# A change to a kernel

A Trainium2 kernel in raw Bass. Each change is traced through the code before it is run; then its result is given, and at the end why.

## The inputs

From the reference program:

~~~python
D_MODEL = 1024
BATCH = 1
SEQ = 256
DEPTH = 1
CHUNK = 64
Q_BLOCK = 128
SB_HEAD_DIM = 64
SB_HEADS = (D_MODEL // 2) // SB_HEAD_DIM
SB_WIDTH = SB_HEADS * SB_HEAD_DIM
GLA_HEADS = 4
GLA_DV = (D_MODEL // 2) // GLA_HEADS
GLA_DK = GLA_DV // 2
GLA_VWIDTH = GLA_HEADS * GLA_DV
GLA_KWIDTH = GLA_HEADS * GLA_DK
GLA_GATE_RANK = 16
GLA_TAU = 16.0
MIX_WIDTH = SB_WIDTH + GLA_VWIDTH
D_FF = 2816
CONV_WIDTH = 3
N_MOD = 6
EPS = 1e-6
IN_SPLITS = (SB_WIDTH, SB_WIDTH, SB_WIDTH,
             GLA_KWIDTH, GLA_KWIDTH, GLA_VWIDTH,
             GLA_VWIDTH, GLA_GATE_RANK)
IN_WIDTH = sum(IN_SPLITS)
DEPTH_2 = 2
N_A = DEPTH_2 // 2
N_B = DEPTH_2 - N_A
N_MEM = 256
HEAD_DIM = 64
RWKV_HEADS = 12
RWKV_DIM = RWKV_HEADS * HEAD_DIM
MEM_HEADS = 4
MEM_DIM = MEM_HEADS * HEAD_DIM
MIX_WIDTH_2 = RWKV_DIM + MEM_DIM
DECAY_LORA = 64
AAA_LORA = 64
MV_LORA = 32
GATE_LORA = 128
RWKV_IN = 3 * RWKV_DIM + DECAY_LORA + AAA_LORA + GATE_LORA
A_IN = RWKV_IN + MEM_DIM
MLA_HEADS = 12
def setup_inputs(seed=0):
    out = dict(first_inputs(seed))
    for name, value in second_inputs(seed + 1).items():
        if name != "x":
            out[name + "_2"] = value
    return out
def setup_inputs(seed=0):
    import zlib
    import numpy as np
    out = dict(_drawn_inputs(seed))
    spreads = {}
    factors = {'g_gla_out': 4.715,
     'g_norm2': 2.838,
     'b_conv': 5.502,
     'mem_norm_g_2': 8.0,
     'a_decay_up_2': 3.223,
     'a_lnx_g_2': 5.925,
     'a_lnx_b_2': 4.498,
     'a_norm2_g_2': 3.463,
     'kv_norm_g_2': 8.0,
     'kv_latent_g_2': 8.0,
     'b_norm1_g_2': 8.0,
     'b_q_norm_g_2': 8.0,
     'b_norm2_g_2': 4.748,
     'final_norm_g_2': 2.854}
    for name, (base, spread) in spreads.items():
        noise = np.random.default_rng([zlib.crc32(name.encode()), seed]).standard_normal(out[name].shape)
        drawn = base * np.exp(spread * noise) if base else spread * noise
        out[name] = __import__('jax').numpy.asarray(drawn.astype(out[name].dtype))
    for name, factor in factors.items():
        out[name] = (out[name] * factor).astype(out[name].dtype)
    return out
~~~

## The kernel

This version passes the check below. Parts that the changes do not touch are left out, as marked.

~~~python
import itertools
import math
from contextlib import ExitStack
import numpy as np
import concourse.bass as bass
from concourse import mybir
F = mybir.dt.float32
R = mybir.dt.float32r
I32 = mybir.dt.int32
ALU = mybir.AluOpType
ACT = mybir.ActivationFunctionType
AX = mybir.AxisListType.X
P = 128
T = 256
# ... lines 15 to 17 left out
NSPLIT = 3
# ... lines 19 to 50 left out
def constants():
# ... lines 52 to 72 left out
    half = 16
    inv = (np.float32(10000.0) ** (-np.arange(half, dtype=np.float32) / np.float32(half))).astype(np.float32)
# ... lines 75 to 112 left out
class Sig:
    def __init__(self, sem, step=1):
        self.sem, self.step, self.now, self.value, self.final = sem, step, 0, {}, False
    def tick(self, key):
        self.now += self.step
        assert self.value.setdefault(key, self.now) == self.now, key
        return self.sem, self.step
    def at(self, key):
        return self.sem, self.value[key] if self.final else self.value.get(key, 1)
# ... lines 122 to 131 left out
MUL, ADD, SUB, MAX, MIN = ALU.mult, ALU.add, ALU.subtract, ALU.max, ALU.min
def build(nc, A, outs):
    ctx = ExitStack()
    with ctx:
        sigs = []
        def sig(name, step=1):
            s = Sig(ctx.enter_context(nc.semaphore(name)), step)
            sigs.append(s)
            return s
        def sb(name, shape, dt=F, scope=ctx, side=None):
            return scope.enter_context(nc.sbuf_tensor(name, shape, dt, side=side))
        d_par, d_con0, d_con, d_x = (sig(f"landed_{n}", 16) for n in ("par", "con0", "con", "x"))
        d_mem, d_wfg = [sig(f"landed_mem{i}", 16) for i in range(4)], sig("landed_wfg", 16)
        d_mkv0 = [sig(f"landed_mkv0_{i}", 16) for i in range(4)]
        d_mkv = [sig(f"landed_mkv{i}", 16) for i in range(1, 4)]
        d_up, d_pos, d_out = (sig(f"landed_{n}", 16) for n in ("up", "pos", "out"))
        d_raw = [sig(f"landed_raw{i}", 16) for i in range(NRAW)]
        hi_made, lo_made = sig("w_hi_made"), sig("w_lo_made")
        chunk_done = sig("chunk_multiplied")
        mkv_done = sig("memory_chunk_multiplied")
        ada_done = sig("ada_chunk_scaled")
        evac_a, evac_v = sig("evacuated_by_act"), sig("evacuated_by_dve")
        h_hi_made, h_lo_made = sig("h_hi_made"), sig("h_lo_made")
        x_made = sig("x_made")
        sq_a, sq_v = sig("square_by_act"), sig("square_added_by_dve")
        rs_p, rs_a = sig("mean_by_pe"), sig("rs_by_act")
        ub_v = sig("scaled_by_dve")
        misc_pool, misc_a, misc_v = sig("const_by_pool"), sig("const_by_act"), sig("const_by_dve")
        ada_p = sig("ada_summed_by_pe")
        mod_v, mod_a = sig("mod_by_dve"), sig("mod_by_act")
        sb_p, sb_a, sb_v = sig("stick_by_pe"), sig("stick_by_act"), sig("stick_by_dve")
# ... lines 163 to 169 stand in the diff
        at_p, at_a, at_v = sig("att_by_pe"), sig("att_by_act"), sig("att_by_dve")
        b_p, b_a, b_v = sig("mla_by_pe"), sig("mla_by_act"), sig("mla_by_dve")
        rope_a, rope_v = sig("rope_by_act"), sig("rope_by_dve")
        vec = sb("vec", [P, NVEC])
        con = sb("con", [P, NCON])
        raw = [sb(f"raw{i}", [P, SLOT]) for i in range(NRAW)]
        sb("pad_low", [P, 32])
        split = []
        for i, n in enumerate((0, 0, 0, 32, 32, 0)):
            if n:
                sb(f"pad_w{i}", [P, n])
            split.append(sb(f"whi{i}" if i < NSPLIT else f"wlo{i - NSPLIT}", [P, SLOT], R))
        hi_s, lo_s = split[0:NSPLIT], split[NSPLIT:2 * NSPLIT]
        X = sb("X", [P, 8, T])
# ... lines 184 to 188 left out
        h_hi = sb("h_hi", [P, 8, T], R, hx, "right")
        h_lo = sb("h_lo", [P, 8, T], R, hx, "right")
        ub = sb("ub", [P, 8, T])
        rs_t = sb("rs_t", [P, T])
        ssb = sb("ssb", [P, 3, T])
        adac = sb("adac", [P, 2, 2, P])
        masks = sb("masks", [P, 7, P], R)
# ... lines 196 to 208 left out
        bank = [two_banks[i // 2][:, 512 * (i % 2):512 * (i % 2) + 512] for i in range(8)]
# ... lines 210 to 217 left out
        def v2(b, n=2):
            return b[:, :].rearrange("p (a t) -> p a t", a=n)
# ... lines 220 to 225 left out
        def sp_chunk(sp, n):
            name, i = order[n]
            w = CHUNKS[name][1]
            if n >= NRAW:
                m = n - NRAW
                if order[m][0] == "ada":
                    sp.wait_ge(*ada_done.at(order[m][1]))
                else:
                    sp.wait_ge(*lo_made.at(split_k[order[m]]))
            sp.dma_start(raw[n % NRAW][:, 0:w], A[name][i]).then_inc(*d_raw[n % NRAW].tick(n))
# ... lines 236 to 241 left out
        def act_split(act, k):
# ... lines 243 to 249 left out
            if order[n] in ROTARY:
                for to, of in TWICE:
                    x = act.activation(by_128(hi_s[k % NSPLIT])[:, :, to], by_96(raw[n % NRAW])[:, :, of], ACT.Copy)
# ... lines 253 to 255 left out
        def dve_split(dve, k):
# ... lines 257 to 262 left out
            if order[n] in ROTARY:
                for to, of in TWICE:
                    x = dve.tensor_tensor(by_128(lo_s[s])[:, :, to], by_96(raw[n % NRAW])[:, :, of],
# ... lines 266 to 270 left out
        def pe_chunk(pe, name, i, b, xhi, xlo, nk, m=P, per=2, tok_major=False, first=None,
                     by_tile=(), run=8, beside=None):
            k = split_k[name, i]
            hi, lo = hi_s[k % NSPLIT], lo_s[k % NSPLIT]
# ... lines 275 to 277 left out
            if by_tile:
                for o, (n, kt) in enumerate(by_tile):
                    a, x = (lo if n == 1 else hi), (xlo if n == 2 else xhi)
# ... lines 281 to 284 left out
                    for j in range(n_j):
                        sp = o == len(by_tile) - 1 and j == n_j - 1
                        i_ = pe.matmul(b[0:m, j * T:(j + 1) * T], a[:, kt * step + j * m:kt * step + j * m + m],
                                       x[:, kt, :], start=o == 0 and j == 0, stop=sp)
                        if sp:
# ... lines 290 to 293 left out
            for n, (a, x) in enumerate(((hi, xhi), (lo, xhi), (hi, xlo))):
# ... lines 295 to 311 left out
                for j in range(n_j):
                    for kt in range(nk):
                        if first is not None and j == 0 and n != 1:
                            first(pe, n, kt)
                        st = n == 0 and j == 0 and kt == 0
                        sp = n == 2 and j == n_j - 1 and kt == nk - 1
# ... lines 318 to 329 left out
        def done_at(name, i):
            return chunk_done.at(split_k[name, i])
# ... lines 332 to 339 left out
        def dve_square(dve, tag, kt):
            if 1 <= kt <= 6:
# ... lines 342 to 344 left out
                dve.tensor_tensor(ssb[:, 0, :], ssb[:, 0, :], ssb[:, 1, :], ADD).then_inc(*sq_v.tick((tag, kt)))
        def x2_buffer(j):
            return ub[:, j, :]
        def act_square_x2(act, kt):
# ... lines 349 to 351 left out
            act.activation(x2_buffer(j), X[:, kt, :], ACT.Square, scale=V("g_final", kt)).then_inc(*sq_a.tick(("x2", kt)))
        def dve_square_x2(dve, kt):
            if 1 <= kt <= 6:
# ... lines 355 to 357 left out
                dve.tensor_tensor(x2_buffer(0), x2_buffer(0), x2_buffer(1), ADD).then_inc(*sq_v.tick(("x2", kt)))
# ... lines 359 to 382 left out
        def dve_scale(dve, tag, kt, src, gains, rs):
            dve.scalar_tensor_tensor(out=ub[:, kt, :], in0=src[:, kt, :], scalar=gains[:, kt:kt + 1], in1=rs,
                                     op0=MUL, op1=MUL).then_inc(*ub_v.tick((tag, kt)))
        def act_shift(act, tag, shift):
            for kt in range(8):
                act.wait_ge(*ub_v.at((tag, kt)))
# ... lines 389 to 457 left out
        def dve_ada(dve, i):
# ... lines 459 to 488 left out
            dve.tensor_tensor(z[0], z[0], z[1], ADD).then_inc(*ada_done.tick(i))
# ... lines 490 to 499 left out
        def dve_mod(dve, o, n, plus, key):
# ... lines 501 to 505 left out
            x.then_inc(*mod_v.tick(key))
# ... lines 507 to 518 left out
        def dve_square8(dve, tag):
            q = squares[tag]
            dve.wait_ge(*sq_a.at((tag, 1)))
            dve.tensor_tensor(q[:, 0:4, :], q[:, 0:4, :], q[:, 4:8, :], ADD).then_inc(*sq_v.tick((tag, 0)))
            dve.wait_ge(*sq_v.at((tag, 0)))
            dve.tensor_tensor(q[:, 0:2, :], q[:, 0:2, :], q[:, 2:4, :], ADD).then_inc(*sq_v.tick((tag, 1)))
# ... lines 525 to 536 left out
        def pe_mkv(pe, c):
            w, b = mkv_w[c], bank[c % 2]
            if c == 0:
                turns = [(j, 2 * part + kt) for part in range(4) for j in range(2) for kt in range(2)]
            else:
                pe.wait_ge(*d_mkv[c - 1].at(0))
                turns = itertools.product(range(2), range(8))
# ... lines 544 to 560 left out
        def act_evac1(act, c):
            name, i = ONE[c]
            b = bank[c % 2]
            if name == "w_in" and i >= 10:
                g = gg[:, 2 * (i - 10):2 * (i - 10) + 2, :]
                act.wait_ge(*done_one(c))
                act.activation(g, v2(b), ACT.Exp, scale=-1.0).then_inc(*evac_a.tick((name, i, "exp")))
# ... lines 568 to 570 left out
                act.activation(g, g, ACT.Exp, scale=-1.0).then_inc(*evac_a.tick((name, i, "sig")))
# ... lines 572 to 592 left out
            act.activation(to, v2(b), ACT.Copy, scale=scale).then_inc(*evac_a.tick((name, i)))
        def dve_evac1(dve, c):
# ... lines 595 to 599 left out
            if name[:3] == "mkv":
                dve.wait_ge(*rs_a.at("mem"))
                to = mkA if name == "mkv_a" else mkB
                dve.tensor_tensor(to[:, :, :], v2(b), bc(rs_m, 2, T), MUL).then_inc(*evac_v.tick((name, i)))
            elif name == "w_gf":
                dve.tensor_copy(gf, b[0:16, 0:T]).then_inc(*evac_v.tick((name, i)))
            elif i == 7:
                dve.tensor_copy(gk[:, :, :], v2(b)).then_inc(*evac_v.tick((name, i)))
            else:
                g = gg[:, 2 * (i - 10):2 * (i - 10) + 2, :]
                dve.wait_ge(*evac_a.at((name, i, "sig")))
                dve.tensor_tensor(g, v2(b), g, MUL).then_inc(*evac_v.tick((name, i)))
# ... lines 612 to 656 left out
        def dve_z(dve, p):
            s = p % NW
            dve.wait_ge(*sb_a.at(("ln", p)))
            dve.scalar_tensor_tensor(out=sW[s][:, :, :], in0=zpair(p), scalar=0.0, in1=sW[s][:, :, :], op0=MAX,
                                     op1=ADD).then_inc(*sb_v.tick(("max", p)))
# ... lines 662 to 694 left out
        def dve_gate(dve):
            dve.wait_ge(*gla_p.at("gate"))
            for j in range(2):
                dve.tensor_scalar(g1[:, j, :], GA[:, j * T:j * T + T], V("b_fg2", j), None,
                                  ADD).then_inc(*gla_v.tick(("bias", j)))
# ... lines 700 to 709 left out
        def dve_scan(dve):
# ... lines 711 to 715 left out
            dve.tensor_tensor_scan(g2f, rmask[:, 0:512], g1f, 0.0, MUL, ADD).then_inc(*gla_v.tick("cum"))
# ... lines 717 to 751 left out
        def dve_kv(dve, p):
# ... lines 753 to 755 left out
            for c in range(4):
                src = (GA, GB)[c % 2][:, (c // 2) * 256:(c // 2) * 256 + 256]
                if c == 0:
                    dve.tensor_copy(S1[:, p, 0, :], src).then_inc(*gla_v.tick(("S", p, 0)))
                else:
                    dve.wait_ge(*gla_v.at(("S", p, c - 1)))
                    dve.scalar_tensor_tensor(out=S1[:, p, c, :], in0=S1[:, p, c - 1, :],
                                             scalar=gdec[:, p * 4 + c:p * 4 + c + 1], in1=src, op0=MUL,
                                             op1=ADD).then_inc(*gla_v.tick(("S", p, c)))
# ... lines 765 to 775 left out
        def dve_go(dve, par):
            dve.wait_ge(*gla_a.at(("sq", par)))
            dve.tensor_copy(og[:, par:4:2, :], v2((GA, GB)[par])).then_inc(*gla_v.tick(("og", par)))
        gsq = [g2, g1]
        def act_gsq(act, par):
            act.wait_ge(*gla_p.at("o"))
            act.activation(gsq[par][:, :, :], v2((GA, GB)[par]), ACT.Square).then_inc(*gla_a.tick(("sq", par)))
# ... lines 783 to 787 left out
        def act_grs(act, par):
            g = gsq[par][:, :, :]
            act.wait_ge(*gla_p.at(("sq", par)))
            act.activation(g, v2((GA, GB)[par]), ACT.Ln, bias=C("eps"), scale=1.0 / 128).then_inc(*gla_a.tick(("ln", par)))
# ... lines 792 to 828 left out
        def act_one(act):
# ... lines 830 to 845 left out
            act.wait_ge(*ub_v.at(("n1", 4)))
# ... lines 847 to 893 left out
        def dve_one(dve):
# ... lines 895 to 903 left out
            for kt in range(0, 8, 4):
                dve.tensor_tensor(ub[:, kt:kt + 4, :], X[:, kt:kt + 4, :], bc(rs_t[:, :], 4, T),
                                  MUL).then_inc(*ub_v.tick(("n1", kt)))
# ... lines 907 to 918 left out
            for kt in range(8):
# ... lines 920 to 922 left out
                dve.tensor_scalar(ub[:, kt, :], ub[:, kt, :], mod[:, 8 + kt:9 + kt], mod[:, kt:kt + 1], MUL,
                                  ADD).then_inc(*ub_v.tick(("h1", kt)))
                dve.wait_ge(*ub_v.at(("h1", kt)))
# ... lines 926 to 1051 left out
        GATE1, GATE2 = mod[:, 16:24], mod[:, 40:48]
# ... lines 1053 to 1065 left out
        def act_residual(act, name, then=None):
            for i in range(4):
                if i == 0 and name == "w_out":
                    act.wait_ge(*ada_p.at(17))
                if i == 3 and then is not None:
                    act.wait_ge(*done_at(name, 3))
                    for kt in range(8):
                        act_gain1(act, then[0], kt, X, then[1], x_made.at((name, kt)))
                for f in (2 * i, 2 * i + 1):
                    act.wait_ge(*x_made.at((name, f)))
                    act_square(act, name, f, X[:, f, :])
                if i < 3 or then is not None:
                    act_split(act, split_k[name, i] + 3)
        def act_residual_a(act):
            def squares(*fs):
                for f in fs:
                    act.wait_ge(*x_made.at(("a_out", f)))
                    act_square(act, "a_out", f, X[:, f, :])
# ... lines 1084 to 1087 left out
            act.wait_ge(*done_at("a_out", 3))
            for kt in range(8):
                act_gain1(act, "nf2", kt, X, V("a_g2", 0, 8), x_made.at(("a_out", kt)))
            squares(4, 5, 6, 7)
            act_split(act, split_k["a_out", 3] + 3)
        def dve_residual_a(dve):
            def tiles(i):
                dve.wait_ge(*done_at("a_out", i))
                for j in range(2):
                    f = 2 * i + j
                    dve.tensor_tensor(X[:, f, :], res_bank("a_out", i)[:, j * T:j * T + T], X[:, f, :],
                                      ADD).then_inc(*x_made.tick(("a_out", f)))
# ... lines 1100 to 1108 left out
            for kt in range(8):
                dve_gain1(dve, "nf2", kt, X, V("a_g2", 0, 8))
# ... lines 1111 to 1113 left out
        def dve_residual(dve, name, then=None):
            for i in range(4):
                dve.wait_ge(*done_at(name, i))
                for j in range(2):
                    f = 2 * i + j
                    src = res_bank(name, i)[:, j * T:j * T + T]
                    if name == "w_out":
                        dve.scalar_tensor_tensor(out=X[:, f, :], in0=src, scalar=GATE1[:, f:f + 1], in1=X[:, f, :],
                                                 op0=MUL, op1=ADD).then_inc(*x_made.tick((name, f)))
                    else:
                        dve.tensor_tensor(X[:, f, :], src, X[:, f, :], ADD).then_inc(*x_made.tick((name, f)))
                if i == 3 and then is not None:
                    for kt in range(8):
                        dve_gain1(dve, then[0], kt, X, then[1])
# ... lines 1128 to 1130 left out
                    dve_square(dve, name, f)
                if name == "w_out" and i == 3:
                    dve_split(dve, split_k[name, 2] + 3)
                    return
                if name != "w_out" or i != 2:
                    dve_split(dve, split_k[name, i] + 3)
                else:
                    dve.wait_ge(*ada_p.at(19))
                    dve_mod(dve, 32, 8, True, "scale2")
                    dve_mod(dve, 24, 8, False, "shift2")
                    dve.wait_ge(*mod_v.at("scale2"))
                    dve.tensor_tensor(mod[:, 32:40], mod[:, 32:40], V("g_norm2", 0, 8), MUL).then_inc(*mod_v.tick("gain2"))
                    dve.wait_ge(*mod_v.at("gain2"))
        wait_bank = {"w_out": lambda pe, i: (wait_evac1(pe, N1 - 4 + i) if i > 1 else pe.wait_ge(*sb_a.at(("w", 2))))}
# ... lines 1145 to 1152 stand in the diff
        DOWN = {"w_up": "w_down", "a_gu": "a_down", "b_gu": "b_down"}
        BEFORE = {"w_up": "w_out", "a_gu": "a_out", "b_gu": "b_out"}
        GAIN = {"a_gu": "a_g2", "b_gu": "b_g2"}
        def pe_ffn(pe, tag, up):
            before = BEFORE[up]
            if up == "w_up":
                pe_spin(pe, bank[5], 3)
                pe_mean(pe, before, bank[4])
                pe_spin(pe, bank[5], 4)
            for i in range(22):
                b = bank[i % 4]
                if i < 4:
                    r = RBANK.get(before, (0, 1, 2, 3)).index(i)
                    pe.wait_ge(*x_made.at((before, 2 * r + 1)))
                elif up == "w_up":
# ... lines 1168 to 1172 left out
                if up == "w_up" and i % 4 == 2 and 2 < i <= 18:
                    pe_ada(pe, 19 + i // 4)
                if i == 0 and up != "w_up":
                    pe_mean(pe, before, bank[4])
            down = DOWN[up]
            for f in range(8):
                b = bank[4 + f % 4]
                if f >= 4:
                    pe.wait_ge(*x_made.at(("down" + tag, f - 4)))
                elif f == 0:
                    pe.wait_ge(*rs_a.at(before))
                elif f == 3 and up == "w_up":
                    pe.wait_ge(*mod_v.at("gate2"))
                for half in range(2):
# ... lines 1187 to 1207 stand in the diff
            before = BEFORE[up]
            if up == "w_up":
                act_rs(act, before, bank[4])
                act_shift(act, "n" + tag, mod[:, 24:32])
                act_split(act, split_k["w_out", 3] + 3)
            for i in range(24):
                if i < 22:
                    b, z = bank[i % 4], u[i % NU]
                    if up == "w_up":
                        act.wait_ge(*done_at(up, i))
                        if i >= NU:
                            act.wait_ge(*m_lo_v.at((tag, i - NU)))
                        for j in range(2):
                            f = i + 22 * j
# ... lines 1222 to 1233 left out
                if i >= 2:
# ... lines 1235 to 1237 left out
                    act.activation(m_hi[:, i - 2, :], u[(i - 2) % NU][:, 0, :], ACT.Copy).then_inc(*m_hi_a.tick((tag, i - 2)))
            down = DOWN[up]
            for f in range(8):
                for half in range(2):
                    act_split(act, split_k[down, 2 * f + half] + 3)
                if then is not None:
                    if f == 0:
                        act.wait_ge(*done_at(up, 21))
                        if tag == "f1":
                            act.wait_ge(*misc_v.at("g12"))
                    act_gain1(act, then[0], f, X, then[1], x_made.at(("down" + tag, f)))
                act.wait_ge(*x_made.at(("down" + tag, f)))
                act_square(act, "down" + tag, f, X[:, f, :])
                if tag == "f1":
                    act_square_x2(act, f)
        def dve_ffn(dve, tag, up, then=None):
            before = BEFORE[up]
            if up == "w_up":
                dve.wait_ge(*rs_a.at(before))
                for kt in range(8):
                    dve_scale(dve, "n" + tag, kt, X, mod[:, 32:40], rs_t[:, :])
                dve_shift(dve, "n" + tag, mod[:, 24:32])
                dve_split(dve, split_k["w_out", 3] + 3)
            for i in range(24):
                if i < 22:
                    b, z = bank[i % 4], u[i % NU]
                    if up == "w_up":
                        for j in (1, 0):
                            f = i + 22 * j
                            dve.wait_ge(*up_a.at((tag, "tap2", i, j)))
                            dve.scalar_tensor_tensor(out=z[:, j, 1:T], in0=b[:, j * T:j * T + T - 1],
                                                     scalar=V("w_conv1", f), in1=z[:, j, 1:T], op0=MUL,
                                                     op1=ADD).then_inc(*up_v.tick((tag, "tap1", i, j)))
                        for j in (1, 0):
                            f = i + 22 * j
                            dve.wait_ge(*up_v.at((tag, "tap1", i, j)))
                            x = dve.scalar_tensor_tensor(out=z[:, j, 2:T], in0=b[:, j * T:j * T + T - 2],
                                                         scalar=V("w_conv0", f), in1=z[:, j, 2:T], op0=MUL, op1=ADD)
                        x.then_inc(*up_v.tick((tag, "tap0", i)))
                    else:
                        dve.wait_ge(*done_at(up, i))
                        if i == 0:
                            dve.wait_ge(*rs_a.at(before))
                        dve.tensor_tensor(z[:, 1, :], b[:, 0:T], rs_t[:, :], MUL).then_inc(*up_v.tick((tag, "rs", i)))
# ... lines 1282 to 1286 left out
                        dve.tensor_tensor(g12[:, :], V("g_final", 0, 8), V("a_g1", 0, 8), MUL).then_inc(*misc_v.tick("g12"))
                        dve_mod(dve, 40, 8, True, "gate2")
                        dve.wait_ge(*mod_v.at("gate2"))
                        dve.wait_ge(*misc_v.at("g12"))
                if 1 <= i < 23:
                    z, b = u[(i - 1) % NU], bank[(i - 1) % 4]
                    dve.wait_ge(*up_a.at((tag, "silu", i - 1)))
                    other = z[:, 0, :] if up == "w_up" else b[:, T:2 * T]
                    dve.tensor_tensor(z[:, 0, :], other, z[:, 1, :], MUL).then_inc(*up_v.tick((tag, "mul", i - 1)))
                if i >= 2:
                    dve.wait_ge(*m_hi_a.at((tag, i - 2)))
                    dve.tensor_tensor(m_lo[:, i - 2, :], u[(i - 2) % NU][:, 0, :], m_hi[:, i - 2, :].bitcast(F),
                                      SUB).then_inc(*m_lo_v.tick((tag, i - 2)))
            down = DOWN[up]
# ... lines 1301 to 1312 stand in the diff
                if then is not None and f == 7:
                    dve_gain1(dve, then[0], f, X, then[1])
                dve_split(dve, split_k[down, 2 * f + 1] + 3)
                if then is not None and f < 7:
                    dve_gain1(dve, then[0], f, X, then[1])
                dve_square(dve, "down" + tag, f)
                if tag == "f1":
                    dve_square_x2(dve, f)
        class Head:
            def __init__(self, key, S, cp, st, rows):
                self.key, self.S, self.cp, self.rows, self.n = key, S, cp, rows, rows[1].stop
                self.mx, self.sums, self.inv = st[:, 0:2], st[:, 2:4], st[:, 4:6]
        ALL_KEYS, CAUSAL = (slice(0, 256), slice(256, 512)), (slice(0, 128), slice(128, 384))
        def qk_mem(q, mk, h):
            r0 = 64 * (h % 2)
            return q[r0:r0 + 64, h // 2, :], mk[r0:r0 + 64, h // 2, :]
        def pe_scores_mem(pe, hd, q, k):
            a, b = hd.rows
            pe.matmul(hd.S[:, a], q[:, 0:P], k, start=True, stop=False)
            pe.matmul(hd.S[:, b], q[:, P:T], k, start=False, stop=True).then_inc(*at_p.tick((hd.key, "s")))
        def dve_maxima(dve, hd):
            dve.wait_ge(*at_p.at((hd.key, "s")))
            for j, w in enumerate(hd.rows):
                x = dve.reduce_max(hd.mx[:, j:j + 1], hd.S[:, w], AX, negate=True)
            x.then_inc(*at_v.tick((hd.key, "max")))
        def act_weights(act, hd, before=None):
            act.wait_ge(*at_v.at((hd.key, "max")))
            if before is not None:
                act.wait_ge(*at_p.at((before.key, "o")))
# ... lines 1342 to 1344 left out
            x.then_inc(*at_a.tick((hd.key, "p")))
        def dve_normed(dve, hd):
            dve.wait_ge(*at_a.at((hd.key, "p")))
            dve.reciprocal(hd.inv, hd.sums).then_inc(*at_v.tick((hd.key, "inv")))
            dve.wait_ge(*at_v.at((hd.key, "inv")))
            for j, w in enumerate(hd.rows):
                x = dve.tensor_scalar(hd.cp[:, w], hd.cp[:, w], hd.inv[:, j:j + 1], None, MUL)
            x.then_inc(*at_v.tick((hd.key, "norm")))
        def pe_turn_q(pe, hd):
            pe.wait_ge(*at_v.at((hd.key, "norm")))
# ... lines 1355 to 1362 left out
            x.then_inc(*at_p.tick((hd.key, "t")))
        def act_turned(act, hd):
            act.wait_ge(*at_p.at((hd.key, "t")))
            act.activation(hd.cp[:, 0:hd.n], hd.S[:, 0:hd.n], ACT.Copy).then_inc(*at_a.tick((hd.key, "t")))
        def pe_weighted(pe, hd, o, v):
            rest = o if hd.rows is ALL_KEYS else o[:, P:T]
            pe.matmul(o, v[:, 0, :], hd.cp[:, 0:T], start=True, stop=False)
            pe.matmul(rest, v[:, 1, :], hd.cp[:, T:hd.n], start=False, stop=True).then_inc(*at_p.tick((hd.key, "o")))
# ... lines 1371 to 1429 left out
        def sp_up(sp):
            sp.wait_ge(*x_made.at(("downf1", 7)))
            sp.dma_start(upda[:, :], A["up_da"]).then_inc(*d_up.tick("da"))
            sp.dma_start(upg[:, :], A["up_g"]).then_inc(*d_up.tick("g"))
# ... lines 1434 to 1437 left out
        def dve_ain(dve, n):
            i = A_IN[n]
            b = ABANK[n]
            dve.wait_ge(*done_at("a_in", n))
            if i == 10:
                dve.scalar_tensor_tensor(out=qm[:, :, :], in0=v2(b), scalar=0.125, in1=bc(rs_t[:, :], 2, T), op0=MUL,
# ... lines 1444 to 1447 left out
            dve.tensor_tensor(ssb[:, 0:2, :], v2(b), bc(rs_t[:, :], 2, T), MUL).then_inc(*in_v.tick(("z", n)))
# ... lines 1449 to 1456 left out
        def act_lora(act):
# ... lines 1458 to 1460 left out
            act.activation(lo2[:, 1, :], lo2[:, 1, :], ACT.Sigmoid).then_inc(*in_a.tick("sig"))
        def dve_shift_token(dve, n):
# ... lines 1463 to 1465 left out
            for j in range(2):
# ... lines 1467 to 1469 left out
                dve.scalar_tensor_tensor(out=o[:, 1:T], in0=ssb[:, j, 0:T - 1], scalar=V("mu", f), in1=o[:, 1:T],
                                         op0=MUL, op1=ADD).then_inc(*in_v.tick(("p", i, j)))
# ... lines 1472 to 1481 left out
        def pe_front(pe, q, s):
            at, rt, b, k, v, t, sg, cu = front_of(q)
            if s == "up":
                pe.wait_ge(*in_a.at("sig"))
# ... lines 1486 to 1507 left out
        def act_front(act, q, s):
# ... lines 1509 to 1548 left out
            if s == "norm":
                act.wait_ge(*fr_p.at((q, "sq")))
                act.activation(t, v2(FA), ACT.Ln, bias=C("tiny")).then_inc(*fr_a.tick((q, "ln")))
# ... lines 1552 to 1625 left out
        def pe_back(pe, q, s):
# ... lines 1627 to 1630 left out
            X, E, XV, Re = blocks(at), blocks(k), blocks(b), k
# ... lines 1632 to 1774 left out
        def act_back(act, q, s):
# ... lines 1776 to 1798 left out
            if s == "N1":
                act.wait_ge(*bk_p.at((q, s)))
                act.activation(b, v2(A[:, 0:512]), ACT.Ln, bias=C("lnx_eps"), scale=1.0 / 64).then_inc(*bk_a.tick((q, "ln")))
                act.wait_ge(*bk_a.at((q, "ln")))
                act.activation(b, b, ACT.Exp, scale=-0.5).then_inc(*bk_a.tick((q, s)))
        def dve_back(dve, q, s):
# ... lines 1805 to 1807 left out
            X = blocks(at)
# ... lines 1809 to 1815 left out
            if s == "D":
                dve.wait_ge(*bk_v.at((q, "lv1")))
                dve.tensor_tensor(D, D, bc(C("id64"), 8, CH), ADD).then_inc(*bk_v.tick((q, s)))
# ... lines 1819 to 1825 left out
            if s[0] == "a":
                dve.wait_ge(*bk_p.at((q, s)))
                dve.tensor_tensor(eight(X), halves_of(A), mask8(LEVELS[int(s[1])]), MUL).then_inc(*bk_v.tick((q, s)))
            if s[0] == "b":
                dve.wait_ge(*bk_p.at((q, s)))
                dve.tensor_tensor(in_turn(D), halves_of(B), in_turn(D), ADD).then_inc(*bk_v.tick((q, s)))
# ... lines 1832 to 1834 left out
            if s == "X3":
                dve.wait_ge(*bk_p.at((q, s)))
                dve.tensor_tensor(by_parity(k), halves_of(A), by_parity(rt), ADD).then_inc(*bk_v.tick((q, s)))
            if s == "X4":
# ... lines 1839 to 1845 left out
                dve.tensor_tensor(QT.rearrange("p (c j) f -> p c j f", j=2),
                                  two[:, :, 256:384].rearrange("p c (j f) -> p c j f", f=CH),
                                  C("id64").rearrange("p (c j f) -> p c j f", c=1, j=1).to_broadcast([P, 2, 2, CH]),
                                  ADD).then_inc(*bk_v.tick((q, s)))
# ... lines 1850 to 1857 left out
            if s == "N0":
                dve.wait_ge(*bk_p.at((q, s)))
                dve.scalar_tensor_tensor(out=rt, in0=v2(B[:, 0:512]), scalar=-1.0 / 64, in1=rt, op0=MUL,
                                         op1=ADD).then_inc(*bk_v.tick((q, s)))
            if s == "N1":
# ... lines 1863 to 1866 left out
                for j in range(2):
                    n = 2 * q + j
                    dve.scalar_tensor_tensor(out=rt[:, j, :], in0=rt[:, j, :], scalar=V("lnx_g", n), in1=t[:, j, :],
                                             op0=MUL, op1=ADD).then_inc(*bk_v.tick((q, "bonus", j)))
                dve.wait_ge(*bk_v.at((q, "bonus", 1)))
                dve.wait_ge(*bk_p.at((q, "gate")))
                dve.tensor_tensor(rt, rt, v2(B[:, 512:1024]), MUL).then_inc(*bk_v.tick((q, "N2")))
        def pe_mem(pe, h, phase):
            hd = headsA[h]
            if phase == "scores":
                if h < 2:
                    pe.wait_ge(*in_v.at(("z", 0)))
                else:
                    pe.wait_ge(*at_a.at((headsA[h - 2].key, "t")))
# ... lines 1881 to 1883 left out
            else:
                pe.wait_ge(*at_a.at((hd.key, "t")))
# ... lines 1886 to 1893 left out
        def act_mem_pair(act, z):
            act.wait_ge(*at_p.at((headsA[2 * z + 1].key, "o")))
# ... lines 1896 to 2185 left out
        def dve_a(dve):
# ... lines 2187 to 2194 left out
            def root():
                dve.wait_ge(*rs_a.at("x2"))
                dve.tensor_tensor(rs_t[:, :], rs1, rs2, MUL).then_inc(*in_v.tick("rs"))
# ... lines 2198 to 2219 left out
            dve.tensor_scalar(oma[:, :], V("k_a", 0, 6), -1.0, 1.0, MUL, ADD).then_inc(*misc_v.tick("oma"))
# ... lines 2221 to 2363 left out
        turns = sb("turns", [P, T], F, sc)
# ... lines 2365 to 2380 left out
        def sp_pos(sp):
            sp.wait_ge(*x_made.at(("downf2", 7)))
            sp.dma_start(posi[:, :], A["pos"].partition_broadcast(P)).then_inc(*d_pos.tick(0))
# ... lines 2384 to 2386 left out
        def pe_scores(pe, s):
            hd = headsB[s]
            if s >= 3:
                pe.wait_ge(*at_a.at((headsB[s - 3].key, "t")))
# ... lines 2391 to 2401 left out
            pe.matmul(hd.S[:, 0:384], M_ID, M_IL, start=False, stop=True).then_inc(*at_p.tick((hd.key, "s")))
        def pe_values(pe, s):
            hd = headsB[s]
            pe.wait_ge(*at_a.at((hd.key, "t")))
# ... lines 2406 to 2412 left out
        def act_mix_b(act, n):
            f = tile_b(n)
            act.wait_ge(*at_p.at((("B", 2 * n + 1), "o")))
            act.wait_ge(*done_at("kv_down", 1))
# ... lines 2417 to 2422 left out
        def dve_angle(dve):
# ... lines 2424 to 2428 left out
            dve.tensor_scalar(turns[:, :], posf[:, :], C("per"), C("turn"), MUL, ADD).then_inc(*rope_v.tick("turns"))
            dve.wait_ge(*rope_v.at("turns"))
            dve.tensor_scalar(turns[:, :], turns[:, :], MAGIC, None, ADD).then_inc(*rope_v.tick("up"))
            dve.wait_ge(*rope_v.at("up"))
            dve.tensor_scalar(turns[:, :], turns[:, :], MAGIC, None, SUB).then_inc(*rope_v.tick("whole"))
        def dve_reduced(dve):
            dve.wait_ge(*rope_v.at("whole"))
            for n, part in enumerate((PI_A, PI_B, PI_C)):
                dve.scalar_tensor_tensor(out=posf[:, :], in0=turns[:, :], scalar=-part, in1=posf[:, :], op0=MUL,
                                         op1=ADD).then_inc(*rope_v.tick(("less", n)))
                dve.wait_ge(*rope_v.at(("less", n)))
            dve.tensor_scalar(posf[:, :], posf[:, :], C("phase"), None, ADD).then_inc(*rope_v.tick("phase"))
# ... lines 2441 to 2446 left out
        def dve_table(dve):
            dve.wait_ge(*rope_a.at("sin"))
            dve.tensor_scalar(qtab[ROPE, :], ktab[ROPE, :], QK_SCALE, None, MUL)
            dve.tensor_scalar(qtab[0:64, :], ktab[0:64, :], 0.0, QK_SCALE, MUL, ADD).then_inc(*rope_v.tick("table"))
# ... lines 2451 to 2478 left out
        def dve_scaled(dve, tag):
            n, o, _ = LAT[tag]
            dve.wait_ge(*rs_a.at(tag))
            for j in range(n):
                dve.scalar_tensor_tensor(out=ub[:, o + j, :], in0=ct[:, j, :],
                                         scalar=V("lat_g" if tag == "lat" else "qn_g", j), in1=rs_l[:, :], op0=MUL,
                                         op1=MUL).then_inc(*ub_v.tick((tag, j)))
        def act_part(act, tag):
            n, o, _ = LAT[tag]
            for j in range(n):
                act.wait_ge(*ub_v.at((tag, j)))
                act.activation(c_hi[:, o + j, :], ub[:, o + j, :], ACT.Copy).then_inc(*b_a.tick((tag, "hi", j)))
        def dve_part(dve, tag):
            n, o, _ = LAT[tag]
            for j in range(n):
                dve.wait_ge(*b_a.at((tag, "hi", j)))
                dve.tensor_tensor(c_lo[:, o + j, :], ub[:, o + j, :], c_hi[:, o + j, :].bitcast(F),
                                  SUB).then_inc(*b_v.tick((tag, "lo", j)))
        def wait_c(tag):
            def first(pe, n, kt):
                if n == 0:
                    pe.wait_ge(*b_a.at((tag, "hi", kt)))
                else:
                    pe.wait_ge(*b_v.at((tag, "lo", kt)))
            return first
        def act_bevac(act, c):
            name, i = BCH[c]
            b = BBANK[c]
            act.wait_ge(*done_at(name, i))
# ... lines 2508 to 2512 left out
        def dve_bevac(dve, c):
            name, i = BCH[c]
            b = BBANK[c]
            dve.wait_ge(*done_at(name, i))
            if c < 5:
                dve.wait_ge(*rs_a.at("downf2"))
            if c == 0:
                dve.tensor_tensor(ct[:, 0:2, :], v2(b), bc(rs_t[:, :], 2, T), MUL).then_inc(*b_v.tick(("evac", c)))
            elif c == 1:
                dve.tensor_tensor(kr[ROPE, :], b[ROPE, 0:T], rs_t[ROPE, :], MUL).then_inc(*b_v.tick(("evac", c)))
# ... lines 2523 to 2528 left out
            elif name == "b_in":
                dve.tensor_tensor(ct[:, 2 * i - 2:2 * i, :], v2(b), bc(rs_t[:, :], 2, T), MUL).then_inc(*b_v.tick(("evac", c)))
            else:
                dve.wait_ge(*rope_v.at("table"))
                dve.tensor_tensor(qc[:, 2 * i:2 * i + 2, :], v2(b), bc(qtab[:, :], 2, T), MUL).then_inc(*b_v.tick(("evac", c)))
# ... lines 2534 to 2653 left out
        def act_b(act):
            def gain():
                act.wait_ge(*done_at("a_down", 15))
# ... lines 2657 to 2876 left out
        def sp_mkv(sp, c):
            name, i = ONE[c]
            sp.dma_start(mkv_w[c], A[name][i]).then_inc(*d_mkv[c - 1].tick(0))
        def sp_program(sp):
            sp.dma_start(vec[:, :], A["vecs"]).then_inc(*d_par.tick(0))
            for n in range(len(order)):
                if n == 0:
                    for h in range(4):
                        t2, c2 = slice(2 * h, 2 * h + 2), slice(512 * h, 512 * h + 512)
                        sp.dma_start(mem[:, t2, :], A["memT"][:, t2, :]).then_inc(*d_mem[h].tick(0))
                        sp.dma_start(mkv_w[0][:, c2], A["mkv_a"][0][:, c2]).then_inc(*d_mkv0[h].tick(0))
                if n == 2:
                    sp.dma_start(con[:, 0:NFIRST], A["cons"][:, 0:NFIRST]).then_inc(*d_con0.tick(0))
                    sp_mkv(sp, 1)
                    sp.dma_start(X[:, :, :], A["xT"]).then_inc(*d_x.tick(0))
# ... lines 2892 to 2895 left out
                if order[n] == WHEN_CON:
                    sp.dma_start(con[:, NFIRST:NCON], A["cons"][:, NFIRST:NCON]).then_inc(*d_con.tick(0))
                    sp.dma_start(wfg[:, :], A["w_fg2"]).then_inc(*d_wfg.tick(0))
# ... lines 2899 to 2903 left out
            for j in range(4):
                sp.wait_ge(*x_made.at(("out", 2 * j + 1)))
                sp.dma_start(outs[:, 2 * j:2 * j + 2, :], X[:, 2 * j:2 * j + 2, :]).then_inc(*d_out.tick(j))
            sp.wait_ge(*d_out.at(3))
# ... lines 2908 to 3031 left out
~~~

## The check

Each version is built for the chip and then run in the instruction-level simulator with its race detector on. The run must end, and the outputs must be finite and agree with the reference within bounds. A version can fail by a data race, a semaphore race, a deadlock, NaN or inf, wrong values, a read of memory that it has not written, or a refusal by the build. The simulator fills memory that was never written with NaN and refuses most reads of bytes that still belong to an earlier tile. The race detector takes semaphore waits and drains, with what follows from them, as order. Queue order serves between TensorE's matmuls and transposes, except in the row-tile case below; on another engine it does not order a compute instruction's write after an earlier compute instruction's read, whatever the distance. It also counts as data races, when nothing orders them, two engines on one PSUM bank and 32-partition quadrant, reads included; two matmuls from different row tiles of one tiling mode into one bank and quadrant; and two Pool instructions in which different Q7 cores both read or both write the same 16 partitions, the cores being counted from each operand's start partition. A wait on an engine's compute instruction covers its earlier compute instructions. Most reads of SBUF or PSUM bytes last written under another tensor's name are refused, padding included.

## Change 1, to the kernel above

~~~diff
--- before.py
+++ after.py
@@ -163,7 +163,7 @@
         gla_p, gla_a, gla_v = sig("gla_by_pe"), sig("gla_by_act"), sig("gla_by_dve")
         mem_a = sig("mem_by_act")
         up_a, up_v, m_hi_a, m_lo_v = sig("up_by_act"), sig("up_by_dve"), sig("m_hi_made"), sig("m_lo_made")
-        down_p = sig("down_by_pe")
+        down_p = sig("down_low_part_multiplied")
         in_a, in_v = sig("rwkv_in_by_act"), sig("rwkv_in_by_dve")
         fr_p, fr_a, fr_v = sig("front_by_pe"), sig("front_by_act"), sig("front_by_dve")
         bk_p, bk_a, bk_v = sig("back_by_pe"), sig("back_by_act"), sig("back_by_dve")
@@ -1145,8 +1145,8 @@
         mix_of = {"w_out": (mm_hi, mm_lo)}
         sc.close()
         s2 = ExitStack()
-        m_hi = sb("m_hi", [P, 22, T], R, s2)
-        m_lo = sb("m_lo", [P, 22, T], R, s2)
+        gated = sb("gated", [P, 2, 22, T], R, s2)
+        m_hi, m_lo = gated[:, 0, :, :], gated[:, 1, :, :]
         NU = 4
         u = [sb(f"u{i}", [P, 2, T], F, s2) for i in range(NU)]
         s2.close()
@@ -1187,21 +1187,28 @@
                     k = split_k[down, 2 * f + half]
                     hi, lo = hi_s[k % NSPLIT], lo_s[k % NSPLIT]
                     pe.wait_ge(*hi_made.at(k))
-                    if f == 0 and half == 1:
-                        turns = [(n, kt) for kt in range(11) for n in range(3)]
+                    if f == 0:
+                        turns = [(n, kt) for kt in range(11) for n in range(2)]
                     else:
-                        turns = [(n, kt) for n in range(3) for kt in range(11)]
+                        turns = [(n, kt) for kt in range(11) for n in range(2)]
+                        if f == 7 and half == 1:
+                            turns = [(n, kt) for n in range(2) for kt in range(11)]
                     for o, (n, kt) in enumerate(turns):
-                        a, x = (lo if n == 1 else hi), (m_lo if n == 2 else m_hi)
+                        g = 11 * half + kt
                         if n == 1:
                             pe.wait_ge(*lo_made.at(k))
                         if f == 0 and n == 0:
-                            pe.wait_ge(*m_hi_a.at((tag, 11 * half + kt)))
-                        if f == 0 and n == 2:
-                            pe.wait_ge(*m_lo_v.at((tag, 11 * half + kt)))
+                            pe.wait_ge(*m_hi_a.at((tag, g)))
+                            pe.wait_ge(*m_lo_v.at((tag, g)))
                         last = o == len(turns) - 1
-                        x_ = pe.matmul(b[:, 0:T], a[:, kt * P:kt * P + P], x[:, 11 * half + kt, :],
-                                       start=half == 0 and o == 0, stop=half == 1 and last)
+                        if n == 0:
+                            x_ = pe.matmul(v2(b), hi[:, kt * P:kt * P + P], gated[:, :, g, :],
+                                           start=half == 0 and o == 0, stop=False)
+                            if f == 7 and half == 1 and kt == 10:
+                                x_.then_inc(*down_p.tick(tag))
+                        else:
+                            x_ = pe.matmul(b[:, 0:T], lo[:, kt * P:kt * P + P], m_hi[:, g, :],
+                                           start=False, stop=half == 1 and last)
                         if last:
                             x_.then_inc(*chunk_done.tick(k))
         def act_ffn(act, tag, up, then=None):
@@ -1301,12 +1308,26 @@
             for f in range(8):
                 b = bank[4 + f % 4]
                 dve_split(dve, split_k[down, 2 * f] + 3)
-                dve.wait_ge(*done_at(down, 2 * f + 1))
                 key = ("down" + tag, f)
+                if f == 7:
+                    dve.wait_ge(*down_p.at(tag))
+                else:
+                    dve.wait_ge(*done_at(down, 2 * f + 1))
                 if up == "w_up":
+                    dve.scalar_tensor_tensor(out=X[:, f, :], in0=b[:, T:2 * T], scalar=GATE2[:, f:f + 1], in1=X[:, f, :],
+                                             op0=MUL, op1=ADD).then_inc(*ub_v.tick(key))
+                    dve.wait_ge(*ub_v.at(key))
+                    if f == 7:
+                        dve.wait_ge(*done_at(down, 15))
                     dve.scalar_tensor_tensor(out=X[:, f, :], in0=b[:, 0:T], scalar=GATE2[:, f:f + 1], in1=X[:, f, :],
                                              op0=MUL, op1=ADD).then_inc(*x_made.tick(key))
                 else:
+                    dve.tensor_tensor(ub[:, f, :], b[:, T:2 * T], rs_t[:, :], MUL).then_inc(*ub_v.tick((key, "low")))
+                    dve.wait_ge(*ub_v.at((key, "low")))
+                    dve.tensor_tensor(X[:, f, :], ub[:, f, :], X[:, f, :], ADD).then_inc(*ub_v.tick((key, "added")))
+                    dve.wait_ge(*ub_v.at((key, "added")))
+                    if f == 7:
+                        dve.wait_ge(*done_at(down, 15))
                     dve.tensor_tensor(ub[:, f, :], b[:, 0:T], rs_t[:, :], MUL).then_inc(*ub_v.tick(key))
                     dve.wait_ge(*ub_v.at(key))
                     dve.tensor_tensor(X[:, f, :], ub[:, f, :], X[:, f, :], ADD).then_inc(*x_made.tick(key))
~~~

### Trace

1. Hunks in the diff's order.
(a) `down_p` gets a new semaphore name, with step 1.
(b) `m_hi` and `m_lo` become halves of one tensor `gated` [P, 2, 22, T], type R, in scope `s2`.
(c) In the down loop of `pe_ffn`, `turns` covers only n = 0 and 1. The n = 0 matmul writes `v2(b)`, all 512 columns of bank 4 + f % 4, with moving operand `gated[:, :, g, :]`. The n = 1 matmul writes columns 0:T with `lo` and `m_hi`. At f = 7, half = 1, kt = 10, n = 0 ticks `down_p`.
(d) In the down loop of `dve_ffn`, f = 7 waits on `down_p` in place of `done_at(down, 15)`. Columns T:2T are read first and added to X, then columns 0:T. `done_at(down, 15)` is waited on between the two at f = 7. `ub_v` gets new ticks.

2. Space and names for hunk (b). The old pair took 2 × 22 × 256 × 4 = 45,056 bytes per partition, and `gated` takes the same. Do all bytes have a writer under the new name? ACT writes `m_hi[:, i - 2, :]` and DVE writes `m_lo[:, i - 2, :]` for i = 2..23, so indices 0..21 of both halves are written. Both are views of `gated`, so no byte is read under another name. The `.bitcast(F)` on `m_hi[:, i - 2, :]` applies to a slice of a slice with the same shape as before.

3. Operand legality of the wide matmul. The stationary operand is `hi[:, kt*P:kt*P+P]`, 128 × 128, type R. The moving operand is [128, 2, 256], which is 512 columns. The halves are 22 × 256 elements apart along the partition, and dim 0 alone carries partitions. The output `v2(b)` is 2 × 256 fp32 = 2 KiB, one bank exactly. The Trainium skill sets the limit at 512 fp32 columns per matmul, so this fits.

4. Accumulation bits. At half = 0, o = 0 the turn is (0, 0), a wide matmul with `start=True`, which overwrites all 512 columns and leaves their bits set. The next turn (1, 0) has start False and adds to columns 0:T. At half = 1, o = 0 start is False, so it accumulates. Columns 0:T end as hi·m_hi + lo·m_hi and columns T:2T as hi·m_lo, the same three products as before, split in two. The f = 7 order (all n = 0, then all n = 1 in half 1) changes only the order of the sums. Half 0 of f = 7 starts with (0, 0) too.

5. Waits at f = 0. The first trip waits for `m_hi_a (tag, 0)` and `m_lo_v (tag, 0)`, and the last for index 21 in half 1. Could PE block a producer of these? Both producers run in the up loop, trips 2..23, before either engine enters its down loop. They depend on `done_at(up, i)`, whose matmuls PE issued earlier. For f > 0 no per-index wait is needed, since PE has already passed index 21 on both semaphores.

6. Weight splits and deadlock. PE at f = 7, half 1 needs `lo_made` of down chunk 15. DVE makes it with `dve_split(dve, split_k[down, 2 * f] + 3)` at f = 6, chunk 12 + 3. That is before the `down_p` wait on the DVE queue. The hi part of chunk 15 comes from ACT's split at the same trip. The split DVE performs just before the f = 7 wait is for k = chunk 14 + 3 = 17, whose slot was last used by chunk 14. The body of `dve_split` is left out; the slot it writes is k % 3, that of chunk 14, so the printed lines call for nothing from chunk 15. No circular wait appears.

7. Bank reuse for f >= 4. PE waits on `x_made (down, f - 4)`. That tick is on the last DVE instruction of the update of X for f - 4, and it follows the high-column read through the `ub_v` wait. So for f = 4, bank 4 is free after both reads. A middle trip, f = 3, bank 7: DVE waits for `done_at(down, 7)`, the last matmul into that bank, before either read. Both reads there are ordered after PE.

8. The last trip, f = 7, bank 4 + 3 = 7. PE, half 1, issues 11 wide matmuls n = 0, kt 0..10, and the eleventh carries `x_.then_inc(*down_p.tick(tag))`. It then issues 11 matmuls n = 1 into `b[:, 0:T]` of bank 7, the last of which ticks `chunk_done`. Nothing holds these back: their only wait is `lo_made.at(k)`, met since f = 6. DVE, after `dve.wait_ge(*down_p.at(tag))`, at once reads `b[:, T:2*T]` of bank 7. The columns are disjoint from 0:T, but is the bank? It is the same 2 KiB bank and all four quadrants. The Trainium skill states that a TensorE write and a VectorE read on one bank and quadrant collide even at disjoint columns.

9. Is some order hidden between them? `dve.wait_ge(*done_at(down, 15))` stands after the high-column read and after `ub_v.at(key)`, so it guards only the second read. PE has no wait on DVE's f = 7 trip between the two groups of matmuls. In the `else` branch (tags with `a_gu`, `b_gu`) the first multiply by `rs_t` reads T:2T under the same `down_p` wait, with `done_at(down, 15)` two instructions later. So every one of the three FFNs has the same unordered pair, the first in the `w_up` one.

10. Remaining DVE places. In the w_up branch, the second `scalar_tensor_tensor` reads X written by the first, and `ub_v.at(key)` lies between them. In the other branch, `ub[:, f, :]` is written, read, and written again, with waits on (key, "low") and (key, "added") between. X is read by ACT only after `x_made`, ticked last. Keys `key`, `(key, "low")` and `(key, "added")` are distinct, so `tick` does not assert. Each instruction has only one PSUM input. The `down_p` tick is one per tag, and only PE increments it.

11. Weighing. Layout, sums, bits and deadlock all close. What stands is step 8: eleven TensorE writes to bank 7, columns 0:256, against a VectorE read of columns 256:512 with no semaphore between them. It exists on every schedule, as the wait that used to cover it has moved below the read. The forecast is a data race reported as a PSUM bank conflict, first met in the `w_up` FFN at f = 7.

Verdict before the run: it fails with a data race (chance of passing: 4 in 100).

### Result

The version failed with a data race.

~~~text
PsumBankConflict: PSUM bank conflict (core 0): DVE READ(banks3) and the earlier PE WRITE(banks3) both use PSUM bank 7, partitions 0-31, and nothing orders them: the earlier instruction is PE instruction #2464 and engine DVE is only synchronized with PE instructions through #2453.
Prior Instruction I-7716 :  PE Matmult wait:S[w_lo_made]>=55 out=[dt.float32@banks3_set+512:[[1024, 128], [1, 256]]] in=[dt.float32r@gated_set+5376:[[11264, 128], [1, 256]], dt.float32r@wlo0_set+1280:[[2048, 128], [1, 128]]] start_tensor_calc=False stop_tensor_calc=True tile_size=(128, 128) tile_position=(0, 0)  update:S[chunk_multiplied]++1
Current Instruction I-3299 : DVE TensorScalarPtr wait:S[down_low_part_multiplied]>=1 out=[dt.float32@X_set+1792:[[2048, 128], [1, 256]]] in=[dt.float32@banks3_set+768:[[1024, 128], [1, 256]], dt.float32@mod_set+47:[[48, 128], [1, 1]], dt.float32@X_set+1792:[[2048, 128], [1, 256]]] op0=AluOpType.mult reverse0=False op1=AluOpType.add reverse1=False apply_transpose=False is_tensor_scalar_addr=False is_scalar_tensor_tensor=True is_tensor_tensor_scan=False negate_second_output=False  update:S[scaled_by_dve]++1
~~~

## Trying a fix

Step 8 found this: I-7716 is the last narrow matmul of the `w_up` FFN, into bank 7, and I-3299 is DVE's read from `banks3_set+768`, its high columns. `down_p` covers PE only through #2453, eleven short of #2464. Both branches need `done_at(down, 15)` before the first read.

~~~diff
--- before.py
+++ after.py
@@ -1312,4 +1312,5 @@
                 if f == 7:
                     dve.wait_ge(*down_p.at(tag))
+                    dve.wait_ge(*done_at(down, 15))
                 else:
                     dve.wait_ge(*done_at(down, 2 * f + 1))
~~~

The added wait is met only by the last matmul into bank 7, so both DVE reads follow every write there, in all three FFNs. PE's down loop needs nothing from DVE's f = 7 trip, so no circular wait arises. The wide matmuls, one `gated` tensor and split sums stay. The remaining risk is a fault in the `a_gu` or `b_gu` branch, where `ub` is now written twice, which the first stop hid; its waits look complete. Chance of passing: 90 in 100.

The patched version passed the check.

The run confirms that the added wait orders both reads of bank 7 in all three FFNs and that the branch for `a_gu` and `b_gu` hides no second fault under the check; the patched version was not run on a chip. The patch cures the fault. It gives up the early read of the high columns at f = 7, and leaves the `down_p` wait and the later `done_at(down, 15)` wait with nothing to add.

## Why change 1 failed

Bank and quadrant decide, not columns: a TensorE write and a VectorE access to one bank and quadrant need an order between them. The rule comes from the check's text and the Trainium skill's PSUM page. Before the change `dve.wait_ge(*done_at(down, 2 * f + 1))` stood ahead of every read. A chip would be harmed where the two accesses overlap in time: the page measures a collision error, status 1004, and mostly wrong data for the reader, disjoint columns included (this kernel not run on a chip).

The trace in hindsight. The forecast was right, and step 8 decided it. Step 9 holds too: the later `done_at(down, 15)` guarded only the second read. Step 6 rested partly on the left-out body of `dve_split`; the passing run settles its doubt about a deadlock. The failing run stopped in the `w_up` FFN, so it did not reach the same pair in the `a_gu` and `b_gu` FFNs. The patched version has the wait ahead of the first read in both branches, and its run went through all three.

To carry over. When a semaphore is moved to an earlier matmul so that VectorE or ScalarE can read part of a PSUM bank sooner, list every later TensorE write to that bank and quadrant that TensorE may issue before it next waits on that read. Disjoint columns do not separate them; another bank, another quadrant or a wait does.
